# A change to a kernel

A Trainium2 kernel in Tile for eight cores. Each change is traced through the code before it is run; then its result is given, and at the end why.

## The inputs

From the reference program:

~~~python
D_MODEL = 1024
BATCH = 1
SEQ = 1024
DEPTH = 2
N_META = 16
D_MIX = 1024
FOURIER_HEADS = 4
FOURIER_HEAD_DIM = 64
D_FOURIER = FOURIER_HEADS * FOURIER_HEAD_DIM
POOL_WINDOWS = (2, 4, 8, 16)
N_POOL_GROUPS = 4
POOL_GROUP_DIM = 64
D_POOL = N_POOL_GROUPS * POOL_GROUP_DIM
MLA_HEADS = 4
QK_NOPE_DIM = 128
QK_ROPE_DIM = 64
V_HEAD_DIM = 128
D_ATTN = MLA_HEADS * V_HEAD_DIM
Q_LORA_RANK = 384
KV_LORA_RANK = 256
ROPE_THETA = 10000.0
QUERY_BLOCK = 128
NORM_EPS = 1e-6
IN_SIZES = (D_FOURIER, D_FOURIER, D_POOL, D_POOL, Q_LORA_RANK, KV_LORA_RANK, QK_ROPE_DIM, D_ATTN)
D_IN = 2 * D_FOURIER + 2 * D_POOL + Q_LORA_RANK + KV_LORA_RANK + QK_ROPE_DIM + D_ATTN
kernel_name = "hymba_fnet_pool_mla_encoder"
_drawn_inputs = setup_float32
def setup_float32(seed: int = 0) -> dict:
    key = jax.random.key(0)
    ks = jax.random.split(key, 13)
    f32 = jnp.float32
    nrm = lambda k, shape, fan: jax.random.normal(k, shape, f32) * (fan ** -0.5)
    return {
        "x": jax.random.normal(ks[0], (BATCH, SEQ, D_MODEL), f32),
        "meta_tokens": jax.random.normal(ks[1], (N_META, D_MODEL), f32),
        "norm_w": 1.0 + 0.02 * jax.random.normal(ks[2], (DEPTH, D_MODEL), f32),
        "w_in": nrm(ks[3], (DEPTH, D_MODEL, D_IN), D_MODEL),
        "fourier_w": nrm(ks[4], (DEPTH, FOURIER_HEADS, FOURIER_HEAD_DIM, FOURIER_HEAD_DIM), FOURIER_HEAD_DIM),
        "pool_w": nrm(ks[5], (DEPTH, N_POOL_GROUPS, POOL_GROUP_DIM, POOL_GROUP_DIM), POOL_GROUP_DIM),
        "pool_scale": 1.0 + 0.02 * jax.random.normal(ks[6], (DEPTH, D_POOL), f32),
        "q_norm_w": 1.0 + 0.02 * jax.random.normal(ks[7], (DEPTH, Q_LORA_RANK), f32),
        "w_uq": nrm(ks[8], (DEPTH, Q_LORA_RANK, MLA_HEADS * (QK_NOPE_DIM + QK_ROPE_DIM)), Q_LORA_RANK),
        "kv_norm_w": 1.0 + 0.02 * jax.random.normal(ks[9], (DEPTH, KV_LORA_RANK), f32),
        "w_ukv": nrm(ks[10], (DEPTH, KV_LORA_RANK, MLA_HEADS * (QK_NOPE_DIM + V_HEAD_DIM)), KV_LORA_RANK),
        "w_out": nrm(ks[11], (DEPTH, D_MIX, D_MODEL), D_MIX),
        "final_norm_w": 1.0 + 0.02 * jax.random.normal(ks[12], (D_MODEL,), f32),
    }
def setup_float32(seed=0):
    import zlib
    import numpy as np
    out = dict(_drawn_inputs(seed))
    spreads = {}
    factors = {'norm_w': 4.224,
     'pool_scale': 7.785,
     'q_norm_w': 8.0,
     'kv_norm_w': 8.0,
     'final_norm_w': 2.888}
    for name, (base, spread) in spreads.items():
        noise = np.random.default_rng([zlib.crc32(name.encode()), seed]).standard_normal(out[name].shape)
        drawn = base * np.exp(spread * noise) if base else spread * noise
        out[name] = __import__('jax').numpy.asarray(drawn.astype(out[name].dtype))
    for name, factor in factors.items():
        out[name] = (out[name] * factor).astype(out[name].dtype)
    return out
def setup_inputs():
    return {k: jnp.asarray(v).astype(jnp.bfloat16) for k, v in setup_float32(0).items()}
~~~

## The kernel

This version passes the check below. Parts that the changes do not touch are left out, as marked.

~~~python
import numpy as np
import concourse.bass as bass
from concourse import mybir
F16 = mybir.dt.float16
F32 = mybir.dt.float32
BF = mybir.dt.bfloat16
AF = mybir.ActivationFunctionType
ALU = mybir.AluOpType
AX = mybir.AxisListType.X
G8 = [list(range(8))]
P = 128
NM = 16
N1 = 144
L = 1040
KD = 8
EPS = 1e-6
SCALE = 192.0 ** -0.5
OUT_S = 8.0
H_S = 1.0 / 16.0
MR = P - NM
GRP = [(0, 1, 2), (3, 4, 5), (6, 7)]
def input_shard_spec():
    return {"x": (None, ("core_a", "core_b", "hbm"), None)}
# ... lines 24 to 26 left out
    cs = np.zeros((8, P, N1), np.float64)
# ... lines 28 to 73 left out
def kernel(tc, ins, outs):
    nc = tc.nc
    tab_np, cs_np, band_np, misc_np = _tables()
    tab_d = nc.inline_tensor(tab_np, name="dft_tab")
    cs_d = nc.inline_tensor(cs_np, name="rope_tab")
    band_d = nc.inline_tensor(band_np, name="band_tab")
    misc_d = nc.inline_tensor(misc_np, name="misc_tab")
    from contextlib import ExitStack
    with ExitStack() as es:
        es.enter_context(tc.manual_schedule(engines={mybir.EngineType.PE, mybir.EngineType.SP, mybir.EngineType.DVE, mybir.EngineType.Activation}))
        Body(es, tc, ins, outs, tab_d, cs_d, band_d, misc_d).run()
class Body:
    def __init__(self, es, tc, ins, outs, tab_d, cs_d, band_d, misc_d):
        self.tc, self.nc, self.ins, self.outs = tc, tc.nc, ins, outs
        self.tab_d, self.cs_d, self.band_d, self.misc_d = tab_d, cs_d, band_d, misc_d
        self.cp = es.enter_context(tc.sbuf_pool(name="const", bufs=1))
        self.wp = es.enter_context(tc.sbuf_pool(name="work", bufs=1))
        self.ap = es.enter_context(tc.sbuf_pool(name="attn", bufs=2))
        self.pA = es.enter_context(tc.psum_pool(name="pA", bufs=2))
        self.pB = es.enter_context(tc.psum_pool(name="pB", bufs=4))
    def psA(self, shape, dt=F32, name="A"):
        return self.pA.tile(shape, dt, name=name, tag="A")
    def psB(self, shape, dt=F32, name="B"):
        return self.pB.tile(shape, dt, name=name, tag="B")
    def gated(self, gate, dma):
        if gate is not None:
            self.tc.add_manual_dep(
                dma.ins, gate.ins.name,
                mybir.DependencyInfo(mybir.DependencyClass.Sync, mybir.DependencyReason.DATA),
                reason="keep the gather ahead of this load on the DMA queues")
        return dma
    CH = [(1408, 1728), (1024, 1408), (0, 256), (512, 768), (1728, 2240), (256, 512), (768, 1024)]
    def load_chunk(self, l, i, gate=None):
        nc = self.nc
        a, b = self.CH[i]
        wi = self.ins["w_in"][l].rearrange("(k p) c -> p k c", p=P)
        t = self.cp.tile([P, KD, b - a], BF, name=f"w_in{l}_{a}", tag=f"w_in_{a}")
        self.w_in[l][(a, b)] = t
        self.gated(gate, nc.sync.dma_start(out=t[:], in_=wi[:, :, a:b]))
    def w(self, l, a, n=P):
        for (lo, hi), t in self.w_in[l].items():
            if lo <= a and a + n <= hi:
                return t[:, :, a - lo:a - lo + n]
    def load_early(self, l):
        nc, cp, ins = self.nc, self.cp, self.ins
        self.load_chunk(l, 0)
        t = cp.tile([P, 2, 4, 256], BF, name=f"w_ukv{l}")
        self.w_ukv.append(t)
        nc.sync.dma_start(out=t[:], in_=ins["w_ukv"][l].rearrange("(k p) (h c) -> p k h c", p=P, h=4))
        self.load_chunk(l, 1)
        t = cp.tile([P, 3, 4, 192], BF, name=f"w_uq{l}")
        self.w_uq.append(t)
        nc.sync.dma_start(out=t[:], in_=ins["w_uq"][l].rearrange("(k p) (h c) -> p k h c", p=P, h=4))
        self.load_chunk(l, 2)
        self.load_chunk(l, 3)
    def load_late(self, l, gate):
        nc, cp, ins = self.nc, self.cp, self.ins
        pid = self.pid
        if l == 0:
            self.gated(gate, nc.sync.dma_start(out=self.tab[:], in_=self.tab_d[bass.ds(pid * P, P), :].rearrange("p (r c) -> p r c", r=9)))
        for i in (4, 5, 6):
            self.load_chunk(l, i, gate)
        for b in range(2):
            for nm, t in (("fourier_w", self.fw_raw[l]), ("pool_w", self.pw_bd[l])):
                src = ins[nm][l].rearrange("(j b) c d -> b c j d", b=2)
                self.gated(gate, nc.sync.dma_start(out=t[64 * b:64 * b + 64, :, 64 * b:64 * b + 64], in_=src[b]))
        if l == 0:
            self.gated(gate, nc.sync.dma_start(out=self.band[:], in_=self.band_d[bass.ds(pid * P, P), :].rearrange("p (g r c) -> p g r c", g=4, r=3)))
        t = cp.tile([P, KD, 1024], BF, name=f"w_out{l}")
        self.w_out.append(t)
        wo = ins["w_out"][l].rearrange("(k p) c -> p k c", p=P)
        self.gated(gate, nc.sync.dma_start(out=t[:, 0:4], in_=wo[:, 0:4]))
        self.gated(gate, nc.sync.dma_start(out=t[:, 4:8], in_=wo[:, 4:8]))
    def run(self):
        tc, nc, cp, wp, ap, ins = self.tc, self.nc, self.cp, self.wp, self.ap, self.ins
        self.w_in = [{}, {}]
        self.w_ukv, self.w_uq, self.w_out = [], [], []
        self.fw_raw = [cp.tile([P, 2, P], BF, name=f"fw{l}") for l in range(2)]
        self.pw_bd = [cp.tile([P, 2, P], BF, name=f"pw{l}") for l in range(2)]
        x_sb = cp.tile([P, 1024], BF, name="x_sb")
        m_sb = cp.tile([P, 1024], BF, name="m_sb")
        vec = cp.tile([32, P], BF, name="vec")
        self.misc = misc = cp.tile([P, 5, P], F16, name="misc")
        self.cs = cs = cp.tile([P, N1], F32, name="cs")
        self.tab = cp.tile([P, 9, 2 * N1], F16, name="tab")
        self.band = cp.tile([P, 4, 3, N1], F16, name="band")
        ones_bf = self.ones_bf = cp.tile([P, P], BF, name="ones_bf")
        nc.vector.memset(ones_bf[:], 1.0)
        nc.vector.memset(m_sb[:], 0.0)
        eps1 = self.eps1 = cp.tile([P, 1], F32, name="eps1")
        nc.gpsimd.memset(eps1[:], EPS * H_S * H_S)
        eps2 = cp.tile([P, 1], F32, name="eps2")
# ... lines 166 to 181 left out
        def warm(n):
            wt = self.psA([P, P], name="warm")
            for i in range(n):
                nc.tensor.matmul(wt[:], ones_bf[:], ones_bf[:], start=True, stop=True)
        warm(24)
        ident = self.ident = misc[:, 0, :]
        self.dup64 = misc[:, 3, :]
        identb = self.identb = cp.tile([P, P], BF, name="identb")
        nc.vector.tensor_copy(identb[:], ident)
        self.ident_h = ident_h = cp.tile([P, P], F16, name="ident_h")
        nc.gpsimd.tensor_scalar(ident_h[:], ident, 1.0 / (H_S * OUT_S), None, op0=ALU.mult)
        self.zeros = cp.tile([P, P], F16, name="zeros")
        nc.gpsimd.memset(self.zeros[:], 0.0)
        self.Pr = [cp.tile([P, 9 * P], F16, name=f"Pr{i}") for i in range(3)]
        for t in self.Pr:
            nc.gpsimd.memset(t[:, 1024:1024 + MR], 0.0)
        self.qmz = cp.tile([P, 4, P], F16, name="qmz")
        nc.gpsimd.memset(self.qmz[:], 0.0)
        self.qrm = cp.tile([P, P], F16, name="qrm")
# ... lines 201 to 203 left out
        vcol = cp.tile([P, 32], F32, name="vcol")
        nc.vector.tensor_copy(vcol[:, :30], pv[:, :30])
        self.qnw = [vcol[:, 16:19], vcol[:, 19:22]]
        self.kvnw = [vcol[:, 22:24], vcol[:, 24:26]]
        self.psc = cp.tile([P, 4], F32, name="psc")
        nc.vector.tensor_scalar(self.psc[:], vcol[:, 26:30], 1.0 / OUT_S, None, op0=ALU.mult)
        nws = cp.tile([P, 8], F32, name="nws")
# ... lines 211 to 213 left out
        for g, ds in enumerate(GRP):
# ... lines 215 to 219 left out
        self.hT, self.xnT, self.sqx = [], [], []
        self.new_stream(0)
        for g, ds in enumerate(GRP):
# ... lines 223 to 227 left out
        for g, ds in enumerate(GRP):
# ... lines 229 to 236 left out
        fs = cp.tile([P, 4], F32, name="fs")
        o_sb = cp.tile([P, 1024], BF, name="o_sb")
# ... lines 239 to 249 left out
    def new_stream(self, l):
        cp = self.cp
        self.hT.append(cp.tile([P, KD, N1], F16, name=f"hT{l}"))
        self.xnT.append(cp.tile([P, KD, N1], F16, name=f"xnT{l}", tag="xnT"))
        self.sqx.append(cp.tile([P, KD, N1], BF, name=f"sqx{l}", tag="sqx"))
    def norm_group(self, l, ps, ds):
        nc = self.nc
        h, x, sq = self.hT[l], self.xnT[l], self.sqx[l]
        sl = slice(ds[0], ds[-1] + 1)
        nc.vector.scalar_tensor_tensor(h[:, sl, :], ps, OUT_S * H_S, self.hT[0][:, sl, :], op0=ALU.mult, op1=ALU.add)
        for d in ds:
            if d % 3 == 2:
                nc.scalar.activation(x[:, d, :], h[:, d, :], AF.Copy, scale=self.nw[l][:, d:d + 1])
            else:
                nc.vector.tensor_scalar(x[:, d, :], h[:, d, :], self.nw[l][:, d:d + 1], None, op0=ALU.mult)
        nc.scalar.activation(sq[:, sl, :], h[:, sl, :], AF.Square)
    def prep_kr(self, l, eng):
        t = self.wp.tile([P, KD, P], BF, name=f"wkr2{l}")
        eng.tensor_copy(t[:, :, 0:64], self.w(l, 1664, 64))
        eng.tensor_copy(t[:, :, 64:96], self.w(l, 1696, 32))
        eng.tensor_copy(t[:, :, 96:128], self.w(l, 1664, 32))
        return t
    def prep_qr(self, l, eng):
        t = self.wp.tile([P, 3, 4, P], BF, name=f"wqr2{l}")
        w = self.w_uq[l]
        eng.tensor_copy(t[:, :, :, 0:64], w[:, :, :, 128:192])
        eng.tensor_copy(t[:, :, :, 64:96], w[:, :, :, 160:192])
        eng.tensor_copy(t[:, :, :, 96:128], w[:, :, :, 128:160])
        return t
    def layer(self, l):
        tc, nc, cp, wp, ap = self.tc, self.nc, self.cp, self.wp, self.ap
        NQ = N1 if l == 0 else P
        X = self.xnT[l]
        w_ukv, w_uq = self.w_ukv[l], self.w_uq[l]
        misc, cs, ident, ones_bf = self.misc, self.cs, self.ident, self.ones_bf
        psA, psB = self.psA, self.psB
        def proj(ps, lhs, n):
            for k in range(KD):
                nc.tensor.matmul(ps, lhs[:, k, :], X[:, k, :n], start=(k == 0), stop=(k == KD - 1))
        def rs(dst, src, tname):
            nc.scalar.activation(dst, src, AF.Ln)
            nc.scalar.activation(dst, dst, AF.Exp, scale=-0.5)
        sK = cp.tile([P, 5, P], F16, name=f"sK{l}")
        sV = cp.tile([P, 512], F16, name=f"sV{l}")
        sF = cp.tile([P, 288], F16, name=f"sF{l}")
        gK = cp.tile([P, 8, 640], F16, name=f"gK{l}", tag="gK")
        gV = cp.tile([P, 8, 512], F16, name=f"gV{l}", tag="gV")
        gF = cp.tile([P, 8, 288], F16, name=f"gF{l}", tag="gF")
        kM = wp.tile([P, 5, NM], F16, name="kM")
        mV = wp.tile([P, 512], F16, name="mV")
        wkr2 = self.prep_kr(l, nc.vector) if l == 0 else self.wkr2
        p0 = psB([P, 3, N1], name="p_kv")
        pq3 = psB([P, 3, N1], name="p_q")
        lk = [self.w(l, 1408), self.w(l, 1536), wkr2]
        lq = [self.w(l, 1024 + j * P) for j in range(3)]
        if l == 0:
            for j in range(2):
                proj(p0[:, j, :], lk[j], N1)
        else:
            for t in (p0, pq3):
                nc.tensor.matmul(t[:], self.zeros[:], self.hT[0][:, 0:3, :], start=True, stop=False)
            for k in range(KD):
                for j in range(3):
                    nc.tensor.matmul(p0[:, j, :], lk[j][:, k, :], X[:, k, :], start=False, stop=(k == KD - 1 and j == 2))
                for j in range(3):
                    nc.tensor.matmul(pq3[:, j, :NQ], lq[j][:, k, :], X[:, k, :NQ], start=False, stop=(k == KD - 1 and j == 2))
        sq = wp.tile([P, 2, N1], BF, name="sq")
        nc.scalar.activation(sq[:], p0[:, 0:2, :], AF.Square)
        pms = psB([P, 2, N1], name="pms")
        if l:
            for k in range(2):
                nc.tensor.matmul(pms[:, 1, :], ones_bf[:], sq[:, k, :], start=(k == 0), stop=(k == 1))
        for k in range(KD):
            nc.tensor.matmul(pms[:, 0, :], ones_bf[:], self.sqx[l][:, k, :], start=(k == 0), stop=(k == KD - 1))
        if l == 0:
            proj(p0[:, 2, :], wkr2[:], N1)
            for k in range(2):
                nc.tensor.matmul(pms[:, 1, :], ones_bf[:], sq[:, k, :], start=(k == 0), stop=(k == 1))
        R1 = wp.tile([P, N1], F32, name="R1")
        we = wp.tile([P, N1], F32, name="we")
        Tk = wp.tile([P, N1], F32, name="Tk")
        nc.vector.tensor_scalar(we[:], pms[:, 0, :], EPS / 1024.0, EPS * EPS * H_S * H_S, op0=ALU.mult, op1=ALU.add)
        nc.vector.scalar_tensor_tensor(Tk[:], pms[:, 1, :], 1.0 / 256.0, we[:], op0=ALU.mult, op1=ALU.add)
        nc.scalar.activation(R1[:], pms[:, 0, :], AF.Ln, scale=1.0 / 1024.0, bias=self.eps1[:])
        nc.scalar.activation(Tk[:], Tk[:], AF.Ln)
        nc.scalar.activation(R1[:], R1[:], AF.Exp, scale=-0.5)
        nc.scalar.activation(Tk[:], Tk[:], AF.Exp, scale=-0.5)
        csR = wp.tile([P, N1], F32, name="csR")
        nc.vector.tensor_tensor(csR[:], cs[:], R1[:], op=ALU.mult)
        ckn = wp.tile([P, 2, N1], F16, name="ckn")
        for ct in range(2):
            nc.vector.scalar_tensor_tensor(ckn[:, ct, :], p0[:, ct, :], self.kvnw[l][:, ct:ct + 1], Tk[:], op0=ALU.mult, op1=ALU.mult)
        krp = wp.tile([P, N1], F16, name="krp")
        nc.vector.tensor_tensor(krp[:], p0[:, 2, :], csR[:], op=ALU.mult)
        if l == 0:
            for j in range(3):
                proj(pq3[:, j, :NQ], lq[j], NQ)
        sqq = wp.tile([P, 3, N1], BF, name="sqq")
        nc.scalar.activation(sqq[:, :, :NQ], pq3[:, :, :NQ], AF.Square)
        psq = psB([P, N1], name="psq")
        for k in range(3):
            nc.tensor.matmul(psq[:, :NQ], ones_bf[:], sqq[:, k, :NQ], start=(k == 0), stop=(k == 2))
        pk = [psB([P, 3, N1], name="pk0"), psB([P, 2, N1], name="pk1")]
        for h in range(4):
            o = pk[h // 3][:, h % 3, :]
            for ct in range(2):
                nc.tensor.matmul(o, w_ukv[:, ct, h, 0:128], ckn[:, ct, :], start=(ct == 0), stop=(ct == 1))
        nc.tensor.matmul(pk[1][:, 1, :], self.dup64, krp[:], start=True, stop=True)
        nc.vector.tensor_copy(sK[:, 0:3, :], pk[0][:, :, 0:P])
        nc.scalar.copy(sK[:, 3:5, :], pk[1][:, :, 0:P])
        nc.scalar.copy(kM[:, 0:3, :], pk[0][:, :, P:N1])
        nc.vector.tensor_copy(kM[:, 3:5, :], pk[1][:, :, P:N1])
        pvv = psA([P, 2, 512], name="pvv")
        for m in range(2):
            for ct in range(2):
                nc.tensor.matmul(pvv[:, m, :], ckn[:, ct, m * NM:m * NM + P], w_ukv[:, ct, :, 128:256], start=(ct == 0), stop=(ct == 1))
        nc.scalar.copy(sV[:], pvv[:, 0, :])
        nc.vector.tensor_copy(mV[:], pvv[:, 1, :])
        with tc.collective(replica_groups=G8, shared_outs=[gK[:], gV[:], gF[:]], sems=3) as cc:
            incs = [cc.remote_dma_broadcast_einops(gK[:], sK[:].rearrange("p a b -> p (a b)"), remote_sem=cc.sems[0], repeat="R p f -> S p R f")]
            incs.append(cc.remote_dma_broadcast_einops(gV[:], sV[:], remote_sem=cc.sems[1], repeat="R p f -> S p R f"))
            Tq = wp.tile([P, N1], F32, name="Tq")
            nc.vector.scalar_tensor_tensor(Tq[:, :NQ], psq[:, :NQ], 1.0 / 384.0, we[:, :NQ], op0=ALU.mult, op1=ALU.add)
            rs(Tq[:, :NQ], Tq[:, :NQ], "tq")
            cqn = wp.tile([P, 3, N1], F16, name="cqn")
            for k in range(3):
                nc.vector.scalar_tensor_tensor(cqn[:, k, :NQ], pq3[:, k, :NQ], self.qnw[l][:, k:k + 1], Tq[:, :NQ], op0=ALU.mult, op1=ALU.mult)
            wqr2 = self.prep_qr(l, nc.vector) if l == 0 else self.wqr2
            uT = wp.tile([P, 4, N1], F16, name="uT")
            pf_ = psB([P, 2, N1], name="p_f")
            proj(pf_[:, 0, :], self.w(l, 0), N1)
            proj(pf_[:, 1, :], self.w(l, 128), N1)
            R1b = R1[:, None, :].to_broadcast([P, 2, N1])
            nc.vector.tensor_tensor(uT[:, 0:2, :], pf_[:], R1b, op=ALU.mult)
            qn = wp.tile([P, 4, N1], F16, name="qn")
            qr = wp.tile([P, 4, N1], F16, name="qr")
            for hp in range(2):
                pq = psB([P, 2, N1], name="pq")
                pr = psB([P, 2, N1], name="pr")
                for hh in range(2):
                    h = hp * 2 + hh
                    for k in range(3):
                        nc.tensor.matmul(pq[:, hh, :NQ], w_uq[:, k, h, 0:128], cqn[:, k, :NQ], start=(k == 0), stop=(k == 2))
                for hh in range(2):
                    h = hp * 2 + hh
                    for k in range(3):
                        nc.tensor.matmul(pr[:, hh, :NQ], wqr2[:, k, h, :], cqn[:, k, :NQ], start=(k == 0), stop=(k == 2))
                nc.scalar.copy(qn[:, hp * 2:hp * 2 + 2, :NQ], pq[:, :, :NQ])
                nc.vector.tensor_tensor(qr[:, hp * 2:hp * 2 + 2, :NQ], pr[:, :, :NQ], cs[:, None, :NQ].to_broadcast([P, 2, NQ]), op=ALU.mult)
            if l == 0:
                qmz, qrm = self.qmz, self.qrm
                for h in range(4):
                    nc.gpsimd.tensor_copy(qmz[:, h, 32 * h:32 * h + NM], qn[:, h, P:N1])
                nc.gpsimd.tensor_copy(qrm[:].rearrange("p (h n) -> p h n", h=4)[:, :, 0:NM], qr[:, :, P:N1])
            pp_ = psB([P, 2, N1], name="p_p")
            proj(pp_[:, 0, :], self.w(l, 512), N1)
            proj(pp_[:, 1, :], self.w(l, 640), N1)
            nc.vector.tensor_tensor(uT[:, 2:4, :], pp_[:], R1b, op=ALU.mult)
            ptk = psB([P, 2, 2, P], F16, name="ptk")
            for m in range(2):
                for j in range(2):
                    nc.tensor.transpose(ptk[:, m, j, :], uT[:, j, m * NM:m * NM + P], ident)
            fM = wp.tile([P, 256], F16, name="fM")
            gate = nc.scalar.copy(sF[:, 0:256], ptk[:, 0].rearrange("p a b -> p (a b)"))
            nc.vector.tensor_copy(fM[:], ptk[:, 1].rearrange("p a b -> p (a b)"))
            ed = sF[:, 256:288].rearrange("p (a e) -> p a e", a=2)
            nc.gpsimd.tensor_copy(ed[:, :, 0:8], uT[:, 2:4, 0:8])
            nc.gpsimd.tensor_copy(ed[:, :, 8:16], uT[:, 2:4, 120:128])
            incs.append(cc.remote_dma_broadcast_einops(gF[:], sF[:], remote_sem=cc.sems[2], repeat="R p f -> S p R f"))
            cc.wait_inc(cc.sems[0], incs[0], acquire=[gK[:]])
            cc.wait_inc(cc.sems[1], incs[1], acquire=[gV[:]])
            cc.wait_inc(cc.sems[2], incs[2], acquire=[gF[:]])
        ptok = wp.tile([P, 3, 256], F16, name="ptok")
        pp2 = psB([P, 2, 2, P], F16, name="pp2")
        for m in range(2):
            for j in range(2):
                nc.tensor.transpose(pp2[:, m, j, :], uT[:, 2 + j, m * NM:m * NM + P], ident)
        nc.vector.tensor_copy(ptok[:, 0:2, :], pp2[:].rearrange("p m a b -> p m (a b)"))
        if l == 0:
# ... lines 429 to 431 left out
        gT = cp.tile([P, 8, N1], F16, name=f"gT{l}", tag="gT")
        mix = cp.tile([P, 8, N1], F16, name=f"mix{l}", tag="mix")
        gcols = [1728, 1856, 1984, 2112, 256, 384, 768, 896]
        late = []
        def flush():
            while late:
                late.pop(0)()
        def gates(grp):
            flush()
            pg = psB([P, 3, N1], name="pg")
            n = len(grp)
            for j, gi in enumerate(grp):
                proj(pg[:, j, :NQ], self.w(l, gcols[gi]), NQ)
            sl = slice(grp[0], grp[-1] + 1)
            graw = ap.tile([P, 3, N1], F16, name="graw")
            gcl = ap.tile([P, 3, N1], F16, name="gcl")
            ge = ap.tile([P, 3, N1], F32, name="ge")
            nc.vector.tensor_tensor(graw[:, :n, :NQ], pg[:, :n, :NQ], R1[:, None, :NQ].to_broadcast([P, n, NQ]), op=ALU.mult)
            nc.vector.tensor_scalar(gcl[:, :n, :NQ], graw[:, :n, :NQ], -43.0, None, op0=ALU.max)
            nc.scalar.activation(ge[:, :n, :NQ], gcl[:, :n, :NQ], AF.Exp, scale=-1.0)
            nc.scalar.activation(ge[:, :n, :NQ], ge[:, :n, :NQ], AF.Ln, bias=1.0)
            nc.scalar.activation(gcl[:, :n, :NQ], ge[:, :n, :NQ], AF.Exp, scale=-1.0)
            late.append(lambda: nc.vector.tensor_tensor(gT[:, sl, :NQ], gcl[:, :n, :NQ], graw[:, :n, :NQ], op=ALU.mult))
        Zs = wp.tile([P, 2, 2, N1], F16, name="Zs")
        def fourier(ct):
            pz = psB([P, 2, N1], name="pz")
            for r in range(9):
                lhs = gF[:, r, ct * P:(ct + 1) * P] if r < 8 else fM[:, ct * P:(ct + 1) * P]
                rhs = self.tab[:, r, :].rearrange("p (a n) -> p a n", a=2)[:, :, :NQ]
                nc.tensor.matmul(pz[:, :, :NQ], lhs, rhs, start=(r == 0), stop=(r == 8))
            nc.vector.tensor_copy(Zs[:, ct, :, :NQ], pz[:, :, :NQ])
        def mixfp():
            nrm = 32.0 / np.sqrt(L * 64.0) / OUT_S
            fAB = wp.tile([P, 2, 2, P], F16, name="fAB")
# ... lines 466 to 469 left out
            nc.scalar.activation(fAB[:, 0], pab[:, 0], AF.Copy, scale=float(nrm))
            nc.scalar.activation(fAB[:, 1], pab[:, 1], AF.Copy, scale=float(-nrm))
            edc = wp.tile([P, 2, 8, 16], F16, name="edc")
            nc.gpsimd.tensor_copy(edc[:], gF[:, :, 256:288].rearrange("p r (a e) -> p a r e", a=2))
            ped = psB([P, 256], F16, name="ped")
            for j in range(2):
                nc.tensor.transpose(ped[:, j * P:(j + 1) * P], edc[:, j].rearrange("p r e -> p (r e)"), ident)
            nc.vector.tensor_copy(ptok[:, 2, :], ped[:])
            py = psB([P, 2, N1], name="py")
            for ct in range(2):
                nc.tensor.matmul(py[:, ct, :NQ], fAB[:, 0, ct, :], Zs[:, ct, 0, :NQ], start=True, stop=False)
                nc.tensor.matmul(py[:, ct, :NQ], fAB[:, 1, ct, :], Zs[:, ct, 1, :NQ], start=False, stop=True)
            nc.vector.tensor_tensor(mix[:, 0:2, :NQ], py[:, :, :NQ], gT[:, 4:6, :NQ], op=ALU.mult)
            pls = wp.tile([P, 2, N1], F16, name="pls")
            for j in range(2):
                pp = psB([P, 2, N1], name="pp")
                for b in range(2):
                    g = 2 * j + b
                    for i, blk in enumerate((0, 2, 1)):
                        nc.tensor.matmul(pp[:, b, :NQ], ptok[:, i, j * P:(j + 1) * P], self.band[:, g, blk, :NQ], start=(i == 0), stop=(i == 2))
                for b in range(2):
                    sl = slice(64 * b, 64 * b + 64)
                    nc.scalar.copy(pls[sl, j, :NQ], pp[sl, b, :NQ])
            pyp = psB([P, 2, N1], name="pyp")
            for j in range(2):
                nc.tensor.matmul(pyp[:, j, :NQ], self.pw_bd[l][:, j, :], pls[:, j, :NQ], start=True, stop=True)
                nc.vector.scalar_tensor_tensor(mix[:, 2 + j, :NQ], pyp[:, j, :NQ], self.psc[:, 2 * l + j:2 * l + j + 1], gT[:, 6 + j, :NQ], op0=ALU.mult, op1=ALU.mult)
        tiles = [0, 1, 4, 2, 3] if l == 0 else [0, 1, 2, 3]
        nt = len(tiles)
        def qside(h):
            if h < 4:
                return [(qn[:, h, 0:P], h), (qr[:, h, 0:P], 4)]
            return [(self.qmz[:, hh, :], hh) for hh in range(4)] + [(self.qrm[:], 4)]
        psm = psB([P, 5, NM], name="psm")
        for h in tiles:
            q = qside(h)
            for c, (a, kk) in enumerate(q):
                nc.tensor.matmul(psm[:, h, :], a, kM[:, kk, :], start=(c == 0), stop=(c == len(q) - 1))
        Sm = wp.tile([P, 5, NM], F32, name="Sm")
        nc.vector.tensor_copy(Sm[:, 0:nt, :], psm[:, 0:nt, :])
        mM = wp.tile([P, 5], F32, name="mM")
        nc.vector.reduce_max(mM[:, 0:nt], Sm[:, 0:nt, :], axis=AX)
        PTs, sms = {}, {}
        def score(i):
            h = tiles[i]
            q = qside(h)
            S = psA([P, 1024], name="S")
            for half in range(2):
                for c, (a, kk) in enumerate(q):
                    nc.tensor.matmul(S[:, half * 512:(half + 1) * 512], a, gK[:, half * 4:half * 4 + 4, kk * P:(kk + 1) * P], start=(c == 0), stop=(c == len(q) - 1))
            mx = ap.tile([P, 4], F32, name="mx")
            nc.vector.reduce_max(mx[:, 0:1], S[:, 0:512], axis=AX)
            nc.vector.tensor_scalar(mx[:, 1:2], mx[:, 0:1], mM[:, h:h + 1], None, op0=ALU.max)
            nc.vector.reduce_max(mx[:, 2:3], S[:, 512:1024], axis=AX)
            nc.vector.tensor_scalar(mx[:, 3:4], mx[:, 2:3], mx[:, 1:2], -SCALE, op0=ALU.max, op1=ALU.mult)
            Pr = self.Pr[i % 3]
            sm = ap.tile([P, 4], F32, name="sm")
            nc.scalar.activation(Pr[:, 0:1024], S[:], AF.Exp, bias=mx[:, 3:4], scale=SCALE, accum_out=sm[:, 1:2])
            nc.scalar.activation(Pr[:, 1024 + MR:], Sm[:, h, :], AF.Exp, bias=mx[:, 3:4], scale=SCALE, accum_out=sm[:, 0:1])
            sms[i] = sm
        def norm(i):
            sm, Pr = sms[i], self.Pr[i % 3]
            nc.vector.tensor_tensor(sm[:, 2:3], sm[:, 0:1], sm[:, 1:2], op=ALU.add)
            nc.vector.reciprocal(sm[:, 3:4], sm[:, 2:3])
            nc.vector.tensor_scalar(Pr[:], Pr[:], sm[:, 3:4], None, op0=ALU.mult)
        def transp(i):
            Pr = self.Pr[i % 3]
            PT = PTs[i] = ap.tile([P, 9, P], F16, name="PT")
            pa = psB([P, 4, P], F16, name="pTa")
            pb = psB([P, 5, P], F16, name="pTb")
            for r in range(9):
                o = pa[:, r, :] if r < 4 else pb[:, r - 4, :]
                nc.tensor.transpose(o, Pr[:, r * P:(r + 1) * P], ident)
            nc.vector.tensor_copy(PT[:, 0:4, :], pa[:])
            nc.vector.tensor_copy(PT[:, 4:9, :], pb[:])
        def pv_(i):
            h, PT = tiles[i], PTs[i]
            def vv(r, hh):
                return gV[:, r, hh * P:(hh + 1) * P] if r < 8 else mV[:, hh * P:(hh + 1) * P]
            if h < 4:
                po = psB([P, P], name="po")
                for r in range(9):
                    nc.tensor.matmul(po[:], vv(r, h), PT[:, r, :], start=(r == 0), stop=(r == 8))
                nc.vector.scalar_tensor_tensor(mix[:, 4 + h, 0:P], po[:], 1.0 / OUT_S, gT[:, h, 0:P], op0=ALU.mult, op1=ALU.mult)
            else:
                po = psB([P, 4, NM], name="pom")
                for hh in range(4):
                    for r in range(9):
                        nc.tensor.matmul(po[:, hh, :], vv(r, hh), PT[:, r, 32 * hh:32 * hh + NM], start=(r == 0), stop=(r == 8))
                nc.vector.scalar_tensor_tensor(mix[:, 4:8, P:N1], po[:], 1.0 / OUT_S, gT[:, 0:4, P:N1], op0=ALU.mult, op1=ALU.mult)
        if l == 0:
            def outproj(ks, last):
                if ks[0] == 0:
                    self.pho = psA([P, 2, 512], name="pho")
                    self.pho2 = psB([P, 2, N1], name="pho2")
                for g, ds in enumerate(GRP):
                    o = self.pho[:, g, 0:3 * N1].rearrange("p (a n) -> p a n", a=3) if g < 2 else self.pho2[:]
                    if ks[0] == 0:
                        nc.tensor.matmul(o, self.zeros[:], X[:, 0:len(ds), :], start=True, stop=False)
                    for j, d in enumerate(ds):
                        for k in ks:
                            nc.tensor.matmul(o[:, j, :], w_out[:, k, d * P:(d + 1) * P], mix[:, k, :], start=False, stop=(last and k == ks[-1] and j == len(ds) - 1))
                    if last:
                        self.norm_group(1, o, ds)
        else:
            def outproj(ks, last):
                if ks[0] == 0:
                    self.pf = psA([P, 1024], name="pfin")
                pf = self.pf
                for half in range(2):
                    sl = slice(half * 512, half * 512 + 512)
                    for k in ks:
                        nc.tensor.matmul(pf[:, sl], mix[:, k, 0:P], w_out[:, k, sl], start=(k == 0), stop=(last and k == ks[-1]))
                    if ks[0] == 0:
                        for dd in range(4):
                            d = half * 4 + dd
                            nc.tensor.matmul(pf[:, d * P:(d + 1) * P], self.hT[1][:, d, 0:P], self.ident_h[:], start=False, stop=False)
        F = [lambda: fourier(0), lambda: fourier(1), lambda: gates((0, 1, 2)), lambda: gates((3, 4, 5)), lambda: gates((6, 7)), mixfp]
        if l:
            F = F[2:5] + F[0:2] + F[5:]
        def fill(n=1):
            for _ in range(n):
                if F:
                    F.pop(0)()
        score(0)
        score(1)
        fill()
        norm(0)
        transp(0)
        fill()
        norm(1)
        fill()
        flush()
        pv_(0)
        for i in range(1, nt - 1):
            score(i + 1)
            transp(i)
            fill()
            norm(i + 1)
            flush()
            pv_(i)
        fill(6)
        flush()
        if l == 0:
            self.wkr2 = self.prep_kr(1, nc.gpsimd)
            self.wqr2 = self.prep_qr(1, nc.gpsimd)
            self.load_late(1, None)
            self.fnw = cp.tile([P, 1024], BF, name="fnw")
            nc.sync.dma_start(out=self.fnw[:], in_=self.ins["final_norm_w"][:].rearrange("(o d) -> o d", o=1).to_broadcast([P, 1024]))
            self.new_stream(1)
        outproj([0, 1, 2, 3] if l else [0, 1, 2, 3, 4, 5, 6], False)
        transp(nt - 1)
        if l:
            outproj([4, 5, 6], False)
        pv_(nt - 1)
        outproj([7], True)
~~~

## The check

Each version is built for the chip and then run in the instruction-level simulator with its race detector on. The run must end, and the outputs must be finite and agree with the reference within bounds. A version can fail by a data race, a semaphore race, a deadlock, NaN or inf, wrong values, a read of memory that it has not written, or a refusal by the build. The simulator fills memory that was never written with NaN and refuses most reads of bytes that still belong to an earlier tile. Tile gives a tile its slot at its first write; tiles of one tag take their slots in the order in which the code first writes them, while other ready work may be reordered; a deadlock over slots is found when the kernel is built.

## Change 1, to the kernel above

~~~diff
--- before.py
+++ after.py
@@ -102,7 +102,7 @@
                 mybir.DependencyInfo(mybir.DependencyClass.Sync, mybir.DependencyReason.DATA),
                 reason="keep the gather ahead of this load on the DMA queues")
         return dma
-    CH = [(1408, 1728), (1024, 1408), (0, 256), (512, 768), (1728, 2240), (256, 512), (768, 1024)]
+    CH = [(1408, 1728), (0, 256), (1024, 1408), (512, 768), (1728, 2240), (256, 512), (768, 1024)]
     def load_chunk(self, l, i, gate=None):
         nc = self.nc
         a, b = self.CH[i]
@@ -117,14 +117,14 @@
     def load_early(self, l):
         nc, cp, ins = self.nc, self.cp, self.ins
         self.load_chunk(l, 0)
+        self.load_chunk(l, 1)
         t = cp.tile([P, 2, 4, 256], BF, name=f"w_ukv{l}")
         self.w_ukv.append(t)
         nc.sync.dma_start(out=t[:], in_=ins["w_ukv"][l].rearrange("(k p) (h c) -> p k h c", p=P, h=4))
-        self.load_chunk(l, 1)
+        self.load_chunk(l, 2)
         t = cp.tile([P, 3, 4, 192], BF, name=f"w_uq{l}")
         self.w_uq.append(t)
         nc.sync.dma_start(out=t[:], in_=ins["w_uq"][l].rearrange("(k p) (h c) -> p k h c", p=P, h=4))
-        self.load_chunk(l, 2)
         self.load_chunk(l, 3)
     def load_late(self, l, gate):
         nc, cp, ins = self.nc, self.cp, self.ins
@@ -298,14 +298,42 @@
         kM = wp.tile([P, 5, NM], F16, name="kM")
         mV = wp.tile([P, 512], F16, name="mV")
         wkr2 = self.prep_kr(l, nc.vector) if l == 0 else self.wkr2
-        p0 = psB([P, 3, N1], name="p_kv")
-        pq3 = psB([P, 3, N1], name="p_q")
         lk = [self.w(l, 1408), self.w(l, 1536), wkr2]
         lq = [self.w(l, 1024 + j * P) for j in range(3)]
+        sq = wp.tile([P, 2, N1], BF, name="sq")
+        sqq = wp.tile([P, 3, N1], BF, name="sqq")
+        uT = wp.tile([P, 4, N1], F16, name="uT")
+        R1 = wp.tile([P, N1], F32, name="R1")
+        we = wp.tile([P, N1], F32, name="we")
+        Tk = wp.tile([P, N1], F32, name="Tk")
+        Tq = wp.tile([P, N1], F32, name="Tq")
+        csR = wp.tile([P, N1], F32, name="csR")
+        ckn = wp.tile([P, 2, N1], F16, name="ckn")
+        cqn = wp.tile([P, 3, N1], F16, name="cqn")
+        krp = wp.tile([P, N1], F16, name="krp")
+        R1b = R1[:, None, :].to_broadcast([P, 2, N1])
+        def stat(o, sqt, m, n):
+            for k in range(m):
+                nc.tensor.matmul(o, ones_bf[:], sqt[:, k, :n], start=(k == 0), stop=(k == m - 1))
+        def q_stats(src):
+            nc.vector.scalar_tensor_tensor(Tq[:, :NQ], src, 1.0 / 384.0, we[:, :NQ], op0=ALU.mult, op1=ALU.add)
+        def q_norm():
+            nc.scalar.activation(Tq[:, :NQ], Tq[:, :NQ], AF.Ln)
+            nc.scalar.activation(Tq[:, :NQ], Tq[:, :NQ], AF.Exp, scale=-0.5)
+            for k in range(3):
+                nc.vector.scalar_tensor_tensor(cqn[:, k, :NQ], pq3[:, k, :NQ], self.qnw[l][:, k:k + 1], Tq[:, :NQ], op0=ALU.mult, op1=ALU.mult)
+        p0 = psB([P, 3, N1], name="p_kv")
+        pfp = psA([P, 2, 512], name="pfp")
+        pf_, pp_ = [pfp[:, i, 0:2 * N1].rearrange("p (a n) -> p a n", a=2) for i in range(2)]
         if l == 0:
-            for j in range(2):
+            for j in range(3):
                 proj(p0[:, j, :], lk[j], N1)
+            nc.scalar.activation(sq[:], p0[:, 0:2, :], AF.Square)
+            pms = psB([P, 3, N1], name="pms")
+            stat(pms[:, 0, :], self.sqx[l], KD, N1)
+            stat(pms[:, 1, :], sq, 2, N1)
         else:
+            pq3 = psB([P, 3, N1], name="p_q")
             for t in (p0, pq3):
                 nc.tensor.matmul(t[:], self.zeros[:], self.hT[0][:, 0:3, :], start=True, stop=False)
             for k in range(KD):
@@ -313,98 +341,66 @@
                     nc.tensor.matmul(p0[:, j, :], lk[j][:, k, :], X[:, k, :], start=False, stop=(k == KD - 1 and j == 2))
                 for j in range(3):
                     nc.tensor.matmul(pq3[:, j, :NQ], lq[j][:, k, :], X[:, k, :NQ], start=False, stop=(k == KD - 1 and j == 2))
-        sq = wp.tile([P, 2, N1], BF, name="sq")
-        nc.scalar.activation(sq[:], p0[:, 0:2, :], AF.Square)
-        pms = psB([P, 2, N1], name="pms")
-        if l:
-            for k in range(2):
-                nc.tensor.matmul(pms[:, 1, :], ones_bf[:], sq[:, k, :], start=(k == 0), stop=(k == 1))
-        for k in range(KD):
-            nc.tensor.matmul(pms[:, 0, :], ones_bf[:], self.sqx[l][:, k, :], start=(k == 0), stop=(k == KD - 1))
-        if l == 0:
-            proj(p0[:, 2, :], wkr2[:], N1)
-            for k in range(2):
-                nc.tensor.matmul(pms[:, 1, :], ones_bf[:], sq[:, k, :], start=(k == 0), stop=(k == 1))
-        R1 = wp.tile([P, N1], F32, name="R1")
-        we = wp.tile([P, N1], F32, name="we")
-        Tk = wp.tile([P, N1], F32, name="Tk")
+            nc.scalar.activation(sq[:], p0[:, 0:2, :], AF.Square)
+            nc.scalar.activation(sqq[:, :, :NQ], pq3[:, :, :NQ], AF.Square)
+            pms = psB([P, 3, N1], name="pms")
+            stat(pms[:, 0, :], self.sqx[l], KD, N1)
+            stat(pms[:, 1, :], sq, 2, N1)
+            stat(pms[:, 2, :NQ], sqq, 3, NQ)
+        for j in range(2):
+            proj(pf_[:, j, :], self.w(l, j * P), N1)
         nc.vector.tensor_scalar(we[:], pms[:, 0, :], EPS / 1024.0, EPS * EPS * H_S * H_S, op0=ALU.mult, op1=ALU.add)
         nc.vector.scalar_tensor_tensor(Tk[:], pms[:, 1, :], 1.0 / 256.0, we[:], op0=ALU.mult, op1=ALU.add)
         nc.scalar.activation(R1[:], pms[:, 0, :], AF.Ln, scale=1.0 / 1024.0, bias=self.eps1[:])
         nc.scalar.activation(Tk[:], Tk[:], AF.Ln)
         nc.scalar.activation(R1[:], R1[:], AF.Exp, scale=-0.5)
         nc.scalar.activation(Tk[:], Tk[:], AF.Exp, scale=-0.5)
-        csR = wp.tile([P, N1], F32, name="csR")
+        if l:
+            q_stats(pms[:, 2, :NQ])
         nc.vector.tensor_tensor(csR[:], cs[:], R1[:], op=ALU.mult)
-        ckn = wp.tile([P, 2, N1], F16, name="ckn")
+        nc.vector.tensor_tensor(krp[:], p0[:, 2, :], csR[:], op=ALU.mult)
         for ct in range(2):
             nc.vector.scalar_tensor_tensor(ckn[:, ct, :], p0[:, ct, :], self.kvnw[l][:, ct:ct + 1], Tk[:], op0=ALU.mult, op1=ALU.mult)
-        krp = wp.tile([P, N1], F16, name="krp")
-        nc.vector.tensor_tensor(krp[:], p0[:, 2, :], csR[:], op=ALU.mult)
-        if l == 0:
-            for j in range(3):
-                proj(pq3[:, j, :NQ], lq[j], NQ)
-        sqq = wp.tile([P, 3, N1], BF, name="sqq")
-        nc.scalar.activation(sqq[:, :, :NQ], pq3[:, :, :NQ], AF.Square)
-        psq = psB([P, N1], name="psq")
-        for k in range(3):
-            nc.tensor.matmul(psq[:, :NQ], ones_bf[:], sqq[:, k, :NQ], start=(k == 0), stop=(k == 2))
+        if l:
+            for j in range(2):
+                proj(pp_[:, j, :], self.w(l, 512 + j * P), N1)
+            nc.vector.tensor_tensor(uT[:, 0:2, :], pf_, R1b, op=ALU.mult)
+            q_norm()
         pk = [psB([P, 3, N1], name="pk0"), psB([P, 2, N1], name="pk1")]
+        nc.tensor.matmul(pk[1][:, 1, :], self.dup64, krp[:], start=True, stop=True)
         for h in range(4):
             o = pk[h // 3][:, h % 3, :]
             for ct in range(2):
                 nc.tensor.matmul(o, w_ukv[:, ct, h, 0:128], ckn[:, ct, :], start=(ct == 0), stop=(ct == 1))
-        nc.tensor.matmul(pk[1][:, 1, :], self.dup64, krp[:], start=True, stop=True)
         nc.vector.tensor_copy(sK[:, 0:3, :], pk[0][:, :, 0:P])
         nc.scalar.copy(sK[:, 3:5, :], pk[1][:, :, 0:P])
-        nc.scalar.copy(kM[:, 0:3, :], pk[0][:, :, P:N1])
-        nc.vector.tensor_copy(kM[:, 3:5, :], pk[1][:, :, P:N1])
         pvv = psA([P, 2, 512], name="pvv")
         for m in range(2):
             for ct in range(2):
                 nc.tensor.matmul(pvv[:, m, :], ckn[:, ct, m * NM:m * NM + P], w_ukv[:, ct, :, 128:256], start=(ct == 0), stop=(ct == 1))
         nc.scalar.copy(sV[:], pvv[:, 0, :])
-        nc.vector.tensor_copy(mV[:], pvv[:, 1, :])
+        nc.vector.tensor_copy(kM[:, 0:3, :], pk[0][:, :, P:N1])
+        nc.vector.tensor_copy(kM[:, 3:5, :], pk[1][:, :, P:N1])
+        nc.scalar.copy(mV[:], pvv[:, 1, :])
         with tc.collective(replica_groups=G8, shared_outs=[gK[:], gV[:], gF[:]], sems=3) as cc:
             incs = [cc.remote_dma_broadcast_einops(gK[:], sK[:].rearrange("p a b -> p (a b)"), remote_sem=cc.sems[0], repeat="R p f -> S p R f")]
             incs.append(cc.remote_dma_broadcast_einops(gV[:], sV[:], remote_sem=cc.sems[1], repeat="R p f -> S p R f"))
-            Tq = wp.tile([P, N1], F32, name="Tq")
-            nc.vector.scalar_tensor_tensor(Tq[:, :NQ], psq[:, :NQ], 1.0 / 384.0, we[:, :NQ], op0=ALU.mult, op1=ALU.add)
-            rs(Tq[:, :NQ], Tq[:, :NQ], "tq")
-            cqn = wp.tile([P, 3, N1], F16, name="cqn")
-            for k in range(3):
-                nc.vector.scalar_tensor_tensor(cqn[:, k, :NQ], pq3[:, k, :NQ], self.qnw[l][:, k:k + 1], Tq[:, :NQ], op0=ALU.mult, op1=ALU.mult)
-            wqr2 = self.prep_qr(l, nc.vector) if l == 0 else self.wqr2
-            uT = wp.tile([P, 4, N1], F16, name="uT")
-            pf_ = psB([P, 2, N1], name="p_f")
-            proj(pf_[:, 0, :], self.w(l, 0), N1)
-            proj(pf_[:, 1, :], self.w(l, 128), N1)
-            R1b = R1[:, None, :].to_broadcast([P, 2, N1])
-            nc.vector.tensor_tensor(uT[:, 0:2, :], pf_[:], R1b, op=ALU.mult)
-            qn = wp.tile([P, 4, N1], F16, name="qn")
-            qr = wp.tile([P, 4, N1], F16, name="qr")
-            for hp in range(2):
-                pq = psB([P, 2, N1], name="pq")
-                pr = psB([P, 2, N1], name="pr")
-                for hh in range(2):
-                    h = hp * 2 + hh
-                    for k in range(3):
-                        nc.tensor.matmul(pq[:, hh, :NQ], w_uq[:, k, h, 0:128], cqn[:, k, :NQ], start=(k == 0), stop=(k == 2))
-                for hh in range(2):
-                    h = hp * 2 + hh
-                    for k in range(3):
-                        nc.tensor.matmul(pr[:, hh, :NQ], wqr2[:, k, h, :], cqn[:, k, :NQ], start=(k == 0), stop=(k == 2))
-                nc.scalar.copy(qn[:, hp * 2:hp * 2 + 2, :NQ], pq[:, :, :NQ])
-                nc.vector.tensor_tensor(qr[:, hp * 2:hp * 2 + 2, :NQ], pr[:, :, :NQ], cs[:, None, :NQ].to_broadcast([P, 2, NQ]), op=ALU.mult)
             if l == 0:
-                qmz, qrm = self.qmz, self.qrm
-                for h in range(4):
-                    nc.gpsimd.tensor_copy(qmz[:, h, 32 * h:32 * h + NM], qn[:, h, P:N1])
-                nc.gpsimd.tensor_copy(qrm[:].rearrange("p (h n) -> p h n", h=4)[:, :, 0:NM], qr[:, :, P:N1])
-            pp_ = psB([P, 2, N1], name="p_p")
-            proj(pp_[:, 0, :], self.w(l, 512), N1)
-            proj(pp_[:, 1, :], self.w(l, 640), N1)
-            nc.vector.tensor_tensor(uT[:, 2:4, :], pp_[:], R1b, op=ALU.mult)
+                pq3 = psB([P, 3, N1], name="p_q")
+                for j in range(3):
+                    proj(pq3[:, j, :NQ], lq[j], NQ)
+                nc.vector.tensor_tensor(uT[:, 0:2, :], pf_, R1b, op=ALU.mult)
+                nc.scalar.activation(sqq[:, :, :NQ], pq3[:, :, :NQ], AF.Square)
+                for j in range(2):
+                    proj(pp_[:, j, :], self.w(l, 512 + j * P), N1)
+                psq = psB([P, N1], name="psq")
+                stat(psq[:, :NQ], sqq, 3, NQ)
+                q_stats(psq[:, :NQ])
+                wqr2 = self.prep_qr(l, nc.vector)
+                q_norm()
+            else:
+                wqr2 = self.wqr2
+            nc.vector.tensor_tensor(uT[:, 2:4, :], pp_, R1b, op=ALU.mult)
             ptk = psB([P, 2, 2, P], F16, name="ptk")
             for m in range(2):
                 for j in range(2):
@@ -419,6 +415,26 @@
             cc.wait_inc(cc.sems[0], incs[0], acquire=[gK[:]])
             cc.wait_inc(cc.sems[1], incs[1], acquire=[gV[:]])
             cc.wait_inc(cc.sems[2], incs[2], acquire=[gF[:]])
+        qn = wp.tile([P, 4, N1], F16, name="qn")
+        qr = wp.tile([P, 4, N1], F16, name="qr")
+        for hp in range(2):
+            pq = psB([P, 2, N1], name="pq")
+            pr = psB([P, 2, N1], name="pr")
+            for hh in range(2):
+                h = hp * 2 + hh
+                for k in range(3):
+                    nc.tensor.matmul(pq[:, hh, :NQ], w_uq[:, k, h, 0:128], cqn[:, k, :NQ], start=(k == 0), stop=(k == 2))
+            for hh in range(2):
+                h = hp * 2 + hh
+                for k in range(3):
+                    nc.tensor.matmul(pr[:, hh, :NQ], wqr2[:, k, h, :], cqn[:, k, :NQ], start=(k == 0), stop=(k == 2))
+            nc.scalar.copy(qn[:, hp * 2:hp * 2 + 2, :NQ], pq[:, :, :NQ])
+            nc.vector.tensor_tensor(qr[:, hp * 2:hp * 2 + 2, :NQ], pr[:, :, :NQ], cs[:, None, :NQ].to_broadcast([P, 2, NQ]), op=ALU.mult)
+        if l == 0:
+            qmz, qrm = self.qmz, self.qrm
+            for h in range(4):
+                nc.gpsimd.tensor_copy(qmz[:, h, 32 * h:32 * h + NM], qn[:, h, P:N1])
+            nc.gpsimd.tensor_copy(qrm[:].rearrange("p (h n) -> p h n", h=4)[:, :, 0:NM], qr[:, :, P:N1])
         ptok = wp.tile([P, 3, 256], F16, name="ptok")
         pp2 = psB([P, 2, 2, P], F16, name="pp2")
         for m in range(2):
@@ -494,12 +510,21 @@
             for j in range(2):
                 nc.tensor.matmul(pyp[:, j, :NQ], self.pw_bd[l][:, j, :], pls[:, j, :NQ], start=True, stop=True)
                 nc.vector.scalar_tensor_tensor(mix[:, 2 + j, :NQ], pyp[:, j, :NQ], self.psc[:, 2 * l + j:2 * l + j + 1], gT[:, 6 + j, :NQ], op0=ALU.mult, op1=ALU.mult)
+        F = [lambda: fourier(0), lambda: fourier(1), lambda: gates((0, 1, 2)), lambda: gates((3, 4, 5)), lambda: gates((6, 7)), mixfp]
+        if l:
+            F = F[2:5] + F[0:2] + F[5:]
+        def fill(n=1):
+            for _ in range(n):
+                if F:
+                    F.pop(0)()
         tiles = [0, 1, 4, 2, 3] if l == 0 else [0, 1, 2, 3]
         nt = len(tiles)
         def qside(h):
             if h < 4:
                 return [(qn[:, h, 0:P], h), (qr[:, h, 0:P], 4)]
             return [(self.qmz[:, hh, :], hh) for hh in range(4)] + [(self.qrm[:], 4)]
+        if l:
+            fill(2)
         psm = psB([P, 5, NM], name="psm")
         for h in tiles:
             q = qside(h)
@@ -541,7 +566,7 @@
                 o = pa[:, r, :] if r < 4 else pb[:, r - 4, :]
                 nc.tensor.transpose(o, Pr[:, r * P:(r + 1) * P], ident)
             nc.vector.tensor_copy(PT[:, 0:4, :], pa[:])
-            nc.vector.tensor_copy(PT[:, 4:9, :], pb[:])
+            nc.scalar.copy(PT[:, 4:9, :], pb[:])
         def pv_(i):
             h, PT = tiles[i], PTs[i]
             def vv(r, hh):
@@ -569,7 +594,9 @@
                     for j, d in enumerate(ds):
                         for k in ks:
                             nc.tensor.matmul(o[:, j, :], w_out[:, k, d * P:(d + 1) * P], mix[:, k, :], start=False, stop=(last and k == ks[-1] and j == len(ds) - 1))
-                    if last:
+                if last:
+                    for g, ds in enumerate(GRP):
+                        o = self.pho[:, g, 0:3 * N1].rearrange("p (a n) -> p a n", a=3) if g < 2 else self.pho2[:]
                         self.norm_group(1, o, ds)
         else:
             def outproj(ks, last):
@@ -584,30 +611,19 @@
                         for dd in range(4):
                             d = half * 4 + dd
                             nc.tensor.matmul(pf[:, d * P:(d + 1) * P], self.hT[1][:, d, 0:P], self.ident_h[:], start=False, stop=False)
-        F = [lambda: fourier(0), lambda: fourier(1), lambda: gates((0, 1, 2)), lambda: gates((3, 4, 5)), lambda: gates((6, 7)), mixfp]
-        if l:
-            F = F[2:5] + F[0:2] + F[5:]
-        def fill(n=1):
-            for _ in range(n):
-                if F:
-                    F.pop(0)()
         score(0)
         score(1)
         fill()
-        norm(0)
-        transp(0)
-        fill()
-        norm(1)
-        fill()
-        flush()
-        pv_(0)
-        for i in range(1, nt - 1):
-            score(i + 1)
+        for i in range(nt - 1):
+            norm(i)
+            if i + 2 < nt:
+                score(i + 2)
             transp(i)
             fill()
-            norm(i + 1)
             flush()
             pv_(i)
+        norm(nt - 1)
+        transp(nt - 1)
         fill(6)
         flush()
         if l == 0:
@@ -617,9 +633,6 @@
             self.fnw = cp.tile([P, 1024], BF, name="fnw")
             nc.sync.dma_start(out=self.fnw[:], in_=self.ins["final_norm_w"][:].rearrange("(o d) -> o d", o=1).to_broadcast([P, 1024]))
             self.new_stream(1)
-        outproj([0, 1, 2, 3] if l else [0, 1, 2, 3, 4, 5, 6], False)
-        transp(nt - 1)
-        if l:
-            outproj([4, 5, 6], False)
+        outproj([0, 1, 2, 3, 4, 5, 6], False)
         pv_(nt - 1)
         outproj([7], True)
~~~

### Trace

**Step 1. The hunks.**
- `CH`: entries 1 and 2 swap. `load_early` issues chunk 1 before `w_ukv` and chunk 2 before `w_uq`.
- `layer`, tiles: `sq`, `sqq`, `uT`, `R1`, `we`, `Tk`, `Tq`, `csR`, `ckn`, `cqn` and `krp` are made earlier. `stat`, `q_stats` and `q_norm` are new helpers.
- `layer`, PSUM: `p_f` and `p_p` become the two banks of `pfp` (tag A, `[P, 2, 512]` F32). `pms` grows to `[P, 3, N1]`. `pq3` moves later in layer 0.
- The `kM` and `mV` copies are reordered, and one changes engine. The `dup64` matmul goes ahead of the heads.
- The `qn`/`qr` block leaves the collective and follows its three waits.
- `F` and `fill` are defined before `tiles`; layer 1 gets `fill(2)` before `psm`.
- `transp`: the `pb` copy goes to ScalarE.
- `outproj` of layer 0: `norm_group` runs in its own loop.
- The driver becomes `for i in range(nt - 1)`, with `norm`, `score(i + 2)`, `transp`, `fill`, `flush`, `pv_`. The last `norm`/`transp` precede `fill(6)`, and `outproj` takes seven columns in both layers.

**Step 2. Weights.** Does a lookup miss its chunk? `self.w` searches by range, not index. Chunks 0 to 3 are still loaded in `load_early` and 4 to 6 in `load_late`, so all seven ranges exist. Only the arrival order changes.

**Step 3. Names.** Is `pq3` defined when `q_norm` runs? In layer 1 it is assigned in the `else:` branch before the call; in layer 0 before the call inside the collective. `wqr2` is set in both branches. `psq` exists in layer 0 only, and layer 1 reads `pms[:, 2, :NQ]`, which `stat(pms[:, 2, :NQ], sqq, 3, NQ)` writes.

**Step 4. Accumulation groups.** `pms` takes 3 × 144 × 4 = 1728 bytes, inside a 2048-byte bank. The Trainium skill's page on PSUM says that a first matmul with the start flag clears the bits of its whole bank and leaves the data. Each `stat` group ends before the next begins, so no open sum is lost. The same holds for `pf_` j = 0, 1 and for `dup64` followed by head 3 in `pk1`. `pf_` and `pp_` lie in separate banks, so reading `pf_` while the PE fills `pp_` shares no bank.

**Step 5. Slots of tag B, four.** Layer 0: `p0`, `pms`, `pk1`, `pk0` take four. `pq3` is the fifth, and needs one of them freed; the last readers of `p0` are `krp` and `ckn`; both precede it and `pk0` already needs `ckn`. `psq` needs one more freed, and `pms` is read by `we`, `Tk` and `R1`. `ptk` needs `pk0` or `pk1`, freed by the `sK` and `kM` copies. In layer 1, `p0`, `pq3`, `pms`, `pk1` fill the four; `pk0` needs one freed, and `cqn`, `q_stats` and `ckn` are all earlier in DVE order. No cycle appears.

**Step 6. Slots of tag A, two.** `pfp`, `pvv`, then S of score 0 and score 1. `pfp` is freed by `nc.vector.tensor_tensor(uT[:, 2:4, :], pp_, R1b, op=ALU.mult)`, `pvv` by the `sV` and `mV` copies. All stand before `score(0)`.

**Step 7. Rings in the driver.** `sm` has two buffers. `score(2)` makes the third; `norm(0)`, the last user of the first, is written just before it. `Pr[i % 3]`: `score(3)` at i = 1 rewrites `Pr[0]`, whose reader `transp(0)` ran in trip 0. `PT` has two buffers: `transp(2)` follows `pv_(0)`, and `transp(4)` follows `pv_(2)`. These rings hold.

**Step 8. Who writes `gT` before `pv_` reads it?** For h < 4, `pv_` ends in `nc.vector.scalar_tensor_tensor(mix[:, 4 + h, 0:P], po[:], 1.0 / OUT_S, gT[:, h, 0:P], ...)`. The only printed writer of `gT` is the lambda that `gates` appends to `late`, run by `flush`. So `gates((0, 1, 2))` must be popped from `F` before `pv_(0)`.

Layer 0: `F` is fourier(0), fourier(1), gates 0–2, gates 3–5, gates 6–7, mixfp, and `fill(2)` is under `if l:`, so it does not run.
- After `score(0)` and `score(1)`: `fill()` pops fourier(0).
- i = 0: `norm(0)`, `score(2)`, `transp(0)`; `fill()` pops fourier(1); `flush()` finds `late` empty; `pv_(0)` has h = 0 and reads `gT[:, 0, 0:P]`.
- i = 1: `fill()` pops gates 0–2; `flush()` writes `gT[:, 0:3]`; `pv_(1)` reads index 1, written.
- i = 2: gates 3–5 are popped and flushed; `pv_(2)` has h = 4 and reads `gT[:, 0:4]`, written.
- i = 3: gates 6–7. Then `fill(6)` runs mixfp.

In the earlier driver three `fill()` calls stood before `pv_(0)`, so gates 0–2 had been popped and flushed. The new driver has two. The read in trip 0 therefore precedes every write of layer 0's `gT`.

**Step 9. Could something else have filled it?** `gT = cp.tile([P, 8, N1], F16, name=f"gT{l}", tag="gT")` is created after the left-out lines 429–431, so those cannot write it. In layer 0 the lines left out of mixfp run only in `fill(6)`. In layer 0 no earlier tile of tag `gT` has been written either, so these bytes are not leftovers of a previous layer. DVE is among the manually scheduled engines, so its multiply is not moved behind the later `flush`. Here no dependency points from this read to a write that is traced after it. The read meets a tile with no data, and possibly no slot yet.

**Step 10. Layer 1.** Here `fill(2)` pops gates 0–2 and 3–5, the next `fill()` pops gates 6–7 (its leading `flush()` writes the earlier parts), and trip 0 flushes the rest ahead of `pv_(0)`. mixfp comes at i = 2, after fourier(0) and fourier(1). The order is sound in layer 1 only.

**Step 11. Remaining places.** The ScalarE copy of `pb` reads PSUM and writes SBUF, which ScalarE may do. `pa` and `pb` are separate tiles, so their banks differ. In the last `outproj` of layer 0, `norm_group` writes `xnT1` over the slot of `xnT0`; the last use of the latter is the zero matmul of the first `outproj` call, already past. `outproj([0..6])` needs `mix` column 6, given by `pv_(3)` with h = 2, and in layer 1 by `pv_(2)`.

**Step 12. Weighing.** One fault stands, and it is certain on every schedule: in layer 0 `pv_(0)` multiplies by `gT[:, 0, 0:P]` before any gate is computed. The forecast is a refusal or report of a read of unwritten memory at that multiply. NaN carried on through `mix` would be the consequence if the read itself were let through, and a build complaint about a tile without a slot is the lesser alternative.

Verdict before the run: it reads memory that it has not written, or goes out of bounds (chance of passing: 3 in 100).

### Result

The version read memory that it had not written, or went out of bounds.

~~~text
concourse.bass_interp.WorkerFailure: Worker process crashed during simulation: 1 (exit code 1), 2 (exit code 1), 3 (exit code 1), 4 (exit code 1), 5 (exit code 1), 6 (exit code 1), 7 (exit code 1), 8 (exit code 1)
Worker 1 raised RuntimeError: Attempt to read data for sbuf tensor gT0_527 (id: 75) accessed memory that's uninitialized
(The other workers' errors are in this exception's `raised`, and on stderr.)
~~~

## Trying a fix

Step 8 found this: `gT0` in the message is layer 0's gate tile, read by `pv_(0)` in trip 0 with nothing flushed into it. The suffix 527, id 75 and the worker numbers only identify. Layer 0 needs a second `fill()` before the loop; layer 1 has its `fill(2)`.

~~~diff
--- before.py
+++ after.py
@@ -614,5 +614,5 @@
         score(0)
         score(1)
-        fill()
+        fill(1 if l else 2)
         for i in range(nt - 1):
             norm(i)
~~~

Layer 0 pops both Fourier parts before the loop, so trip 0 runs and flushes gates 0 to 2 ahead of `pv_(0)`, trip 1 gate 3 ahead of the meta tile, trip 2 the last gates ahead of `mixfp` in trip 3. Layer 1 is unchanged. Each `pz` is copied out at once, so the four B slots still turn over. The remaining risk is a second fault in the large change, hidden by this early stop. Chance of passing: 86 in 100.

The patched version passed the check.

The run confirms that a second filler before the loop puts layer 0's first gates ahead of `pv_(0)`, and that no hidden second fault shows; the patched version was not run on a chip. The patch cures the fault. It gives up the place of `fourier(1)` between `transp(0)` and `pv_(0)` in layer 0. The other hunks passed only together, so none is proven alone.

## Why change 1 failed

The rule comes from the code: the filler that writes a consumer's operand must be popped, and its deferred part flushed, ahead of that consumer. In the kernel before the change, three `fill()` calls and a `flush()` before `pv_(0)` ensured this.

A chip would be harmed too (not run): by the code the multiply precedes the gate's computation, so unrelated SBUF bytes would enter `mix`.

The trace in hindsight. The forecast was right, and step 8 decided it by popping `F` trip by trip. Step 9 rightly excluded any other writer.

Step 1 is false in "one changes engine": two of the `kM` and `mV` copies do. `kM[:, 0:3, :]` goes from `nc.scalar.copy` to `nc.vector.tensor_copy`, and `mV` goes the other way. Nothing later depends on it. Step 10's aside is loose: the leading `flush()` of gates((6, 7)) writes only `gT[:, 3:6]`, because that of gates((3, 4, 5)) has already written `gT[:, 0:3]`; its conclusion stands.

Step 2 rests partly on left-out lines, because the calls of `load_early` and of layer 0's `load_late` are not printed.

The result settles step 12's doubt: the read itself was refused, so neither NaN nor a build complaint came first. The pass of the patched version leaves the conclusions of steps 3 to 7 and 11 unrefuted in the simulator.

To carry over. When a driver loop that pops filler closures is rewritten, pop the list by hand for each layer up to every consumer, and check that the closure writing its operand has been popped and its deferred part flushed by then.
